# A change to a kernel

A Trainium2 kernel in raw Bass. Each change is traced through the code before it is run; then its result is given, and at the end why.

## The inputs

From the reference program:

~~~python
D_MODEL = 1024
BATCH = 1
SEQ = 256
DEPTH = 2
N_MIXERS = 2
N_POOL_GROUPS = 4
POOL_GROUP = D_MODEL // N_POOL_GROUPS
POOL_WINDOWS = (2, 4, 8, 16)
N_HEADS = 16
QK_NOPE = 64
QK_ROPE = 32
V_HEAD = 64
Q_LORA = D_MODEL // 4
KV_LORA = D_MODEL // 8
ROPE_THETA = 10000.0
D_FF = 11 * D_MODEL // 4
Q_BLOCK = 128
EPS = 1e-6
N_MOD = 9
N_POOL_LAYERS = (DEPTH + 1) // 2
N_MLA_LAYERS = DEPTH // 2
ATTN_SCALE = (QK_NOPE + QK_ROPE) ** -0.5
DEPTH_2 = 1
N_HEADS_A = 8
N_KV_HEADS_A = 2
HEAD_DIM_A = 64
IDX_HEADS = 8
IDX_DIM = 64
TOPK_MAX = 256
CONV_CH = 512
CONV_WIDTH = 31
N_MEM = 256
MEM_HEADS = 4
MEM_HEAD_DIM = 128
N_BRANCHES = 3
N_GROUPS = 4
EXPERTS_PER_GROUP = 8
N_EXPERTS = N_GROUPS * EXPERTS_PER_GROUP
TOP_K_INNER = 2
D_FF_EXPERT = 256
IN_COLS = sum(SPLIT_SIZES)
_drawn_inputs = setup_inputs
def setup_inputs(seed=0):
    out = dict(first_inputs(seed))
    for name, value in second_inputs(seed + 1).items():
        if name != "x":
            out[name + "_2"] = value
    return out
def setup_inputs(seed=0):
    import zlib
    import numpy as np
    out = dict(_drawn_inputs(seed))
    spreads = {}
    factors = {'pool_b': 2.883,
     'mla_q_norm': 4.269,
     'g_mix_2': 3.305,
     'b_gate_2': 8.0,
     'g_qa_2': 8.0,
     'g_ka_2': 8.0,
     'g_idx_k_2': 5.437,
     'conv_b_2': 8.0,
     'ln_g_2': 15.05,
     'ln_b_2': 37.712,
     'g_mem_2': 8.0,
     'g_qm_2': 8.0,
     'g_km_2': 8.0,
     'b_rg_2': 64.0,
     'b_re_2': 58.167,
     'g_ffn_2': 7.681}
    for name, (base, spread) in spreads.items():
        noise = np.random.default_rng([zlib.crc32(name.encode()), seed]).standard_normal(out[name].shape)
        drawn = base * np.exp(spread * noise) if base else spread * noise
        out[name] = __import__('jax').numpy.asarray(drawn.astype(out[name].dtype))
    for name, factor in factors.items():
        out[name] = (out[name] * factor).astype(out[name].dtype)
    return out
~~~

## The kernel

This version passes the check below. Parts that the changes do not touch are left out, as marked.

~~~python
from contextlib import ExitStack
import numpy as np
import concourse.bass as bass
from concourse import mybir
F32 = mybir.dt.float32
F32R = mybir.dt.float32r
I32 = mybir.dt.int32
AF = mybir.ActivationFunctionType
ALU = mybir.AluOpType
AX_X = mybir.AxisListType.X
P = 128
T = 2
S = 256
D = 1024
KD = D // P
# ... lines 16 to 18 left out
NRAW = 6
NUNIT = 6
NADA = 3
NFF = 11
# ... lines 23 to 28 left out
CONVW = 31
YB = [[0, 1], [2, 3]]
AB = [4, 5]
# ... lines 32 to 39 stand in the diff
ADA_AT.update({(1, 0, _b): _left.pop(0) for _b in range(2, 5)})
ADA_GAP[1, 0] = [_left.pop(0) for _ in range(2)]
ADA_MLA = [_left.pop(0) for _ in range(3)]
ADA_DVE = list(ADA_AT.values())
assert not _left
# ... lines 45 to 47 left out
    def put(self, *name):
        self.n += 1
        if name:
            self.same(*name)
        return 1
# ... lines 53 to 67 left out
class Engine:
# ... lines 69 to 72 left out
        self.later, self.rate, self.after = Later(), 1.5, None
        self.holder = {}
    def wait_ge(self, sem, value):
        if value > self.top.get(sem.name, 0):
            self.e.wait_ge(sem, value)
            self.top[sem.name] = value
    def own(self):
        self.wait_ge(self.sem, self.values.n)
    def frees(self, bank, sem, values, *name):
        self.holder[bank] = (sem, values, name)
    def take(self, bank):
        if bank in self.holder:
            sem, values, name = self.holder[bank]
            self.wait_ge(sem, values(*name))
# ... lines 87 to 90 left out
class Later:
    def __init__(self):
        self.steps, self.left = [], 0.0
    def add(self, step, name=None):
        self.steps.append([step, next(step), name])
    def one(self):
        step, weight, name = self.steps[0]
        weight = next(step, None)
        if weight is None:
            self.steps.pop(0)
# ... lines 101 to 107 left out
    def flush(self, name=None):
        while self.steps and (name is None or any(s[2] == name for s in self.steps)):
            self.one()
        self.left = 0.0
def plan(I):
    chunks, units = [], []
    def rows(key, w, k0, kk, c0, n, conv=True):
        v = w.rearrange("(k p) n -> p k n", p=P)[:, k0:k0 + kk, c0:c0 + n]
        chunks.append((key, [(v, 0)], kk, n, conv))
    def block(key, w, c0, n, K=KD):
        for k0 in range(0, K, 4):
            rows(key, w, k0, 4, c0, n)
    def wide(key, w, r0):
        v = w[r0:r0 + 256, :].rearrange("(k p) n -> p k n", p=P)
        chunks.append((key, [(v, 0)], 2, D, True))
# ... lines 123 to 125 left out
    def ffn(i, s):
        w = I["ffn_w_in"][i, s].rearrange("(k p) (g n) -> p k g n", p=P, g=2)
        for b in range(NFF):
            for k0 in (0, 4):
                pieces = [(w[:, k0:k0 + 4, g, b * 256:(b + 1) * 256], g * 256) for g in (0, 1)]
                chunks.append((("fi", i, s, b), pieces, 4, 512, True))
            if b:
                wide(("fo", i, s, b - 1), I["ffn_w_out"][i, s], (b - 1) * 256)
        wide(("fo", i, s, NFF - 1), I["ffn_w_out"][i, s], (NFF - 1) * 256)
    for a in ADA_ORDER[:4]:
        ada(*a)
# ... lines 137 to 145 stand in the diff
    for a in ADA_GAP[0, 1]:
        ada(*a)
    ffn(1, 0)
# ... lines 149 to 152 left out
    for nm in ("mla_w_uk", "mla_w_uv"):
        chunks.append(((nm,), [(I[nm].rearrange("a c h d -> c a (h d)"), 0)], 1, 1024, False))
    for k in range(2):
        v = I["mla_w_uq"][0].rearrange("(k p) h d -> p k (h d)", p=P)[:, k:k + 1, :]
        chunks.append((("uq",), [(v, 0)], 1, 1536, False))
# ... lines 158 to 162 left out
    for c0, n in PROJ:
        block(("pj",), I["w_in_2"][0], c0, n)
# ... lines 165 to 173 left out
    for _ in range(2):
# ... lines 175 to 179 left out
        main = main or len(chunks)
    for m, (key, pieces, kk, n, conv) in enumerate(chunks):
        if conv:
            units += [(m, h, kk // 2, n) for h in range(2)]
    return chunks, units, main
def build(nc, I, out_ap):
    ctx = ExitStack()
    with ctx:
# ... lines 188 to 191 left out
        pe_done, act_done, dve_done = sem("pe_done"), sem("act_done"), sem("dve_done")
        tp, ta, tv = Values(), Values(), Values()
        PS = ctx.enter_context(nc.psum_tensor("banks", [P, 8, 512], F32))
        PB = [PS[:, i, :] for i in range(8)]
# ... lines 196 to 200 left out
        hh = sb("hh", [P, KD, S], F32R)
        hl = sb("hl", [P, KD, S], F32R)
        Gs = sb("Gs", [P, 3, D])
        G = [Gs[:, i, :] for i in range(3)]
# ... lines 205 to 210 left out
        full = sb("full", [P, 2, 512])
# ... lines 212 to 215 left out
        st = sb("st", [P, 280])
# ... lines 217 to 221 left out
        sum4 = sb("sum4", [P, P])
# ... lines 223 to 243 left out
        xn = Arena()(T, D)
# ... lines 245 to 260 left out
        def col(nm, k):
            return cc[:, where[nm] + k:where[nm] + k + 1]
# ... lines 263 to 265 left out
        zT = A(KD, S)
        rc = A(4, S)
        pbb = A(D)
        psb = A(D)
        mrow = xn
# ... lines 271 to 308 left out
        dg = [v[:, t, h * P:(h + 1) * P] for v in (mask, score) for t in range(T) for h in range(2)]
# ... lines 310 to 324 left out
        chunks, units, main_chunks = plan(I)
# ... lines 326 to 329 left out
        ring = [sem(f"ring{i}") for i in range(NRAW)]
        ada_ring = [sem(f"ada_ring{i}") for i in range(NADA)]
        landed, fills = [], [0] * NRAW
# ... lines 333 to 343 left out
        def take_raw(eng, key):
            m = eng.chunk_at
            k, pieces, kk, n, conv = chunks[m]
            assert k[:len(key)] == key and not conv, (k, key)
            eng.chunk_at += 1
            return m, raw[m % NRAW][:, 0:kk * n].rearrange("p (k n) -> p k n", n=n)
        def stream(sp, lo, hi):
            for m in range(lo, hi):
                if m >= NRAW:
                    if chunks[m - NRAW][4]:
                        sp.wait_ge(dve_done, tv("lo", unit_of[m - NRAW, 1]))
                    else:
                        sp.wait_ge(pe_done, tp("raw", m - NRAW))
                key, pieces, kk, n, conv = chunks[m]
                slot = raw[m % NRAW][:, 0:kk * n].rearrange("p (k n) -> p k n", n=n)
                for v, c0 in pieces:
                    sp.e.dma_start(slot[:, :, c0:c0 + v.shape[-1]], v).then_inc(ring[m % NRAW], 16)
# ... lines 361 to 366 left out
        def split_high(act, upto):
            while may_split(act, upto):
# ... lines 369 to 371 left out
                act.wait_ge(ring[m % NRAW], landed[m])
                if u >= NUNIT:
                    act.wait_ge(pe_done, tp("used", u - NUNIT))
                act.e.activation(uh[r][:, 0:w], raw[m % NRAW][:, h * w:(h + 1) * w], AF.Copy).then_inc(
# ... lines 376 to 412 left out
        def linear(pe, key, K, lhi, llo, ready, banks, first=True, last=True, mid=None, tiles=T, done=None):
# ... lines 414 to 443 left out
        def loaded(name):
            if name not in L:
                L[name] = sem(f"load_{name}")
            return L[name]
        def keep_busy(pe, b, n):
            pe.take(b)
            pe.wait_ge(loaded("ident"), 16)
            pe.wait_ge(loaded("sum4"), 16)
            for _ in range(n):
                pe.e.matmul(PB[b][:, 0:P], ident[:, :], sum4[:, :], start=True, stop=True)
        def skip_raw(eng, key):
            take_raw(eng, key)
        def idle(*weights):
            for w in weights:
                yield w
        def ada_parts_pe(pe, a, b):
# ... lines 460 to 468 left out
            for k in range(KD):
                m, w = got[k // 4]
                g = (k + 1) % 4
                pe.wait_ge(ring[m % NRAW], landed[m])
# ... lines 473 to 485 left out
        def ada_total_pe(pe, a, b, buf):
            pe.wait_ge(act_done, ta("ada_c", a))
            pe.wait_ge(loaded("sum4"), 16)
            pe.take(b)
            pe.e.matmul(PB[b], sum4[:, :], buf, start=True, stop=True).then_inc(pe_done, tp.put("ada_t", a))
            pe.frees(b, dve_done, tv, "ada_e", a)
        def ada_end_dve(dve, a, b):
            i, j = a
            s, kind, half = i * 3 + j // 6, (j // 2) % 3, j % 2
            dve.wait_ge(pe_done, tp("ada_t", a))
            if kind == 2:
                g = G[s % 3][:, half * 512:half * 512 + 512]
                dve.wait_ge(loaded(f"G{s}"), 16)
                dve.e.scalar_tensor_tensor(g, PB[b], 1.0, g, ALU.add, ALU.mult).then_inc(
                    dve_done, tv.put("ada_e", a))
                return
            d = full[:, 1, :].rearrange("p (a b) -> p a b", b=P)
            dst = ab[:, s, 1 - kind, half * 4:half * 4 + 4]
            dve.own()
            dve.e.tensor_tensor(d, PB[b].rearrange("p (a b) -> p a b", b=P),
                                ident[:, :].unsqueeze(1).to_broadcast([P, 4, P]), ALU.mult).then_inc(
                dve_done, tv.put())
            dve.own()
            dve.e.tensor_reduce(dst, d, AX_X, ALU.add).then_inc(dve_done, tv.put())
            if kind == 1:
                gc_ = ngc[:, i * 48 + (s % 3) * 16 + half * 4:i * 48 + (s % 3) * 16 + half * 4 + 4]
                dve.own()
                dve.e.scalar_tensor_tensor(dst, dst, 1.0, gc_, ALU.add, ALU.mult).then_inc(dve_done, tv.put())
            tv.same("ada_e", a)
# ... lines 515 to 533 left out
        def ada_sums_dve(dve, a):
            n, r = ADA_DVE.index(a), a[0] * 18 + a[1]
            buf = acc[n % 2]
            for k in range(KD):
# ... lines 538 to 541 left out
                if k == 0:
                    dve.wait_ge(act_done, ta("sc"))
                    if n >= 2:
                        dve.wait_ge(pe_done, tp("ada_t", ADA_DVE[n - 2]))
# ... lines 546 to 558 left out
        def ada_sum_pe(pe, w, a, b):
# ... lines 560 to 562 left out
            pe.e.matmul(PB[b], ones[:, :], acc[ADA_DVE.index(a) % 2], start=True, stop=True).then_inc(
# ... lines 564 to 591 left out
        def rstd_act(act, q, c):
            act.wait_ge(dve_done, tv("v", q))
            act.e.activation(st[:, 160:160 + c], st[:, 128:128 + c], AF.Sqrt).then_inc(act_done, ta.put("root", q))
        def squares_act(act, dst, src, *name, junk=full[:, :, :].rearrange("p a b -> p (a b)")):
            act.own()
            act.e.activation(junk, src, AF.Square, accum_out=dst).then_inc(act_done, ta.put(*name))
# ... lines 598 to 602 left out
        def diag_dve(dve, q):
# ... lines 604 to 606 left out
            for t in range(T):
                dve.e.tensor_scalar(dgx[t], ident[:, :], st[:, 6 + t:7 + t], None, ALU.mult).then_inc(
                    dve_done, tv.put("dg", q, t))
        def turn_pe(pe, q, K, src, ready, bk=(4, 5, 6, 7), diag=False, last=("tl",), by=None):
            ready()
            pe.wait_ge(loaded("ident"), 16)
            for g in range(K // 2):
                b = bk[g % 4]
                pe.take(b)
                for k in range(2):
                    for t in range(T):
                        o = PB[b][:, k * S + t * P:k * S + (t + 1) * P]
                        if diag:
                            mm = pe.e.matmul(o, src(t, 2 * g + k), dgx[t], start=True, stop=True)
                        else:
                            mm = pe.e.transpose(o, src(t, 2 * g + k), ident[:, :])
                mm.then_inc(pe_done, tp.put("T", q, g))
                sem_, values = by or (dve_done, tv)
                pe.frees(b, sem_, values, last[0], q, g)
# ... lines 626 to 629 left out
        def plain_act(act, q, K, dst, bk=(4, 5, 6, 7)):
            for g in range(K // 2):
                act.wait_ge(pe_done, tp("T", q, g))
                act.e.activation(dst[:, 2 * g:2 * g + 2, :], bank_parts(bk[g % 4]), AF.Copy).then_inc(
                    act_done, ta.put("th", q, g))
        def plain_dve(dve, q, K, dst_h, dst_l, bk=(4, 5, 6, 7)):
# ... lines 636 to 640 left out
        def scaled_act(act, q, K, dst):
            for g in range(K // 2):
                act.wait_ge(dve_done, tv("tf", q, g))
                act.e.activation(dst[:, 2 * g:2 * g + 2, :], full_parts(g), AF.Copy).then_inc(
                    act_done, ta.put("th", q, g))
                split_high(act, act.unit_at + g + 1)
# ... lines 647 to 650 left out
        def scaled_dve(dve, q, K, dst_h, dst_l, scale, bias, bk=(4, 5, 6, 7)):
            for g in range(K // 2):
                dve.wait_ge(pe_done, tp("T", q, g))
                dve.own()
                for k in range(2):
                    tf = dve.e.tensor_scalar(full_parts(g)[:, k, :], bank_parts(bk[g % 4])[:, k, :], scale(2 * g + k),
                                             bias(2 * g + k), ALU.mult, ALU.add)
                    tf.then_inc(dve_done, tv.put())
                tv.same("tf", q, g)
                if g:
                    low_dve(dve, q, g - 1, dst_h, dst_l)
                split_low(dve, dve.unit_at + g + 1)
            low_dve(dve, q, K // 2 - 1, dst_h, dst_l)
        def parts_ready(pe, q):
            return lambda k: pe.wait_ge(dve_done, tv("tl", q, k // 2))
        def pre_pe(pe, s, gap=()):
            def ready():
                pe.wait_ge(dve_done, tv("dg", s, 1))
            pe.later.flush()
            gap_totals_pe(pe, gap)
            if s:
                keep_busy(pe, AB[1], 12)
            turn_pe(pe, s, KD, lambda t, k: x[:, t, k * P:(k + 1) * P], ready, diag=True, last=("tf",))
            keep_busy(pe, 0, 5)
        def pre_act(act, s, gap=(), first=False):
            act.later.flush()
            if not first:
                diag_act(act, s, lambda t: act.wait_ge(dve_done, tv("x", s - 1, t)))
            gap_copies_act(act, gap)
            scaled_act(act, s, KD, hh)
        def pre_dve(dve, s, gap=(), first=False):
            dve.later.flush()
            if not first:
                diag_dve(dve, s)
            gap_totals_dve(dve, gap)
            scaled_dve(dve, s, KD, hh, hl, lambda k: ab[:, s, 0, k:k + 1], lambda k: ab[:, s, 1, k:k + 1])
        def post_act(act, s, *name):
            act.wait_ge(loaded("sum4"), 16)
            act.e.activation(st[:, 258:259], sum4[:, 0:1], AF.Sqrt).then_inc(act_done, ta.put())
            act.wait_ge(pe_done, tp(*name))
            squares_act(act, st[:, 4:5], ypsum2(0), "sq", s, 0)
            act.wait_ge(dve_done, tv("mul", s, 1))
            squares_act(act, st[:, 5:6], ypsum2(1), "sq", s, 1)
            rstd_act(act, ("post", s), T)
        def post_dve(dve, s, weight, *name):
            dve.wait_ge(pe_done, tp(*name))
            dve.own()
            dve.e.tensor_tensor(xn[:, 1, :], ypsum2(1), G[s % 3], ALU.mult).then_inc(dve_done, tv.put("mul", s, 1))
            dve.wait_ge(act_done, ta("sq", s, 0))
            dve.e.tensor_tensor(xn[:, 0, :], ypsum2(0), G[s % 3], ALU.mult).then_inc(dve_done, tv.put("mul", s, 0))
            dve.wait_ge(act_done, ta("sq", s, 1))
            update_dve(dve, s, weight)
        def update_dve(dve, s, weight):
            rstd_dve(dve, ("post", s), st[:, 6:8], st[:, 4:6], D, weight)
            dve.own()
            for t in range(T):
                dve.e.scalar_tensor_tensor(x[:, t, :], xn[:, t, :], st[:, 6 + t:7 + t], x[:, t, :], ALU.mult,
                                           ALU.add).then_inc(dve_done, tv.put("x", s, t))
        def y_frees(pe, *name):
# ... lines 710 to 716 stand in the diff
                for f in range(2):
                    for t in range(T):
                        mm = pe.e.transpose(PB[6][:, f * S + t * P:f * S + (t + 1) * P],
                                            ug[b % 2][:, t, f * P:(f + 1) * P], ident[:, :])
                mm.then_inc(pe_done, tp.put("gT", q, b))
                pe.frees(6, dve_done, tv, "gl", q, b)
            def outp(b):
                n = b % 2
                linear(pe, down(b), 2, lambda k, t: gT_h[n][:, k, t * P:(t + 1) * P],
                       lambda k, t: gT_l[n][:, k, t * P:(t + 1) * P],
                       lambda k: pe.wait_ge(dve_done, tv("gl", q, b)), YB, first=(b == 0), last=(b == nb - 1),
                       done=("out", q, b))
            for b in range(nb):
                linear(pe, up(b), KD, lh, ll, ready, [[AB[0]], [AB[1]]],
                       mid=(lambda b=b: spread(b - 1)) if b else None, done=("h", q, b))
                for t in range(T):
                    pe.frees(AB[t], dve_done, tv, "ug", q, b, t)
                if b:
# ... lines 735 to 742 stand in the diff
                    act.wait_ge(pe_done, tp("out", q, b - 2))
                act.e.activation(gT_h[b % 2][:, :, :], PB[6][:, :].rearrange("p (a b) -> p a b", b=S),
                                 AF.Copy).then_inc(act_done, ta.put("gh", q, b))
            for b in range(nb):
                units_act(act, up(b), KD, mid=(lambda b=b: spread(b - 1)) if b else None)
                act.wait_ge(pe_done, tp("h", q, b))
                if b:
                    act.wait_ge(dve_done, tv("ug", q, b - 1, 1))
                for t in range(T):
                    act.e.activation(sg[:, t, :], PB[AB[t]][:, 0:256], AF.Silu).then_inc(
                        act_done, ta.put("silu", q, b, t))
                if b:
# ... lines 755 to 762 stand in the diff
                dve.e.tensor_tensor(gT_l[n][:, :, :], PB[6][:, :].rearrange("p (a b) -> p a b", b=S),
                                    gT_h[n][:, :, :].bitcast(F32), ALU.subtract).then_inc(
                    dve_done, tv.put("gl", q, b))
            for b in range(nb):
                units_dve(dve, up(b), KD, mid=(lambda b=b: spread(b - 1)) if b else None)
                if b >= 2:
                    dve.wait_ge(pe_done, tp("gT", q, b - 2))
                for t in range(T):
                    dve.wait_ge(act_done, ta("silu", q, b, t))
                    o, u = ug[b % 2][:, t, :], PB[AB[t]][:, 256:512]
                    if combine:
                        mul = dve.e.scalar_tensor_tensor(o, sg[:, t, :], comb[:, t, b:b + 1], u, ALU.mult, ALU.mult)
                    else:
                        mul = dve.e.tensor_tensor(o, sg[:, t, :], u, ALU.mult)
                    mul.then_inc(dve_done, tv.put("ug", q, b, t))
                if b:
# ... lines 779 to 784 stand in the diff
        def down_key(i, s):
# ... lines 786 to 792 stand in the diff
                    pe.later.add(ada_sum_pe(pe, 1.3, ADA_AT[i, s, b - 1], 7))
                if (i, s, b) in ADA_AT:
# ... lines 795 to 804 stand in the diff
                    act.later.add(idle(1.3))
                if (i, s, b) in ADA_AT:
# ... lines 807 to 815 stand in the diff
                    dve.later.add(end_step_dve(dve, 1.3, ADA_AT[i, s, b - 1], 7))
                if (i, s, b) in ADA_AT:
# ... lines 818 to 824 stand in the diff
                ada_parts_pe(pe, a, 6 + n)
        def gap_skip(eng, pieces):
# ... lines 827 to 830 left out
        def start_pe(pe):
# ... lines 832 to 837 left out
            for n, a in enumerate(ADA_ORDER[:4]):
                ada_parts_pe(pe, a, n)
            for n, a in enumerate(ADA_ORDER[:4]):
# ... lines 841 to 845 left out
        def start_act(act):
# ... lines 847 to 849 left out
            for n, a in enumerate(ADA_ORDER[:4]):
# ... lines 851 to 853 left out
        def start_dve(dve):
# ... lines 855 to 858 left out
            for n, a in enumerate(ADA_ORDER[:4]):
                ada_skip(dve, a)
                ada_end_dve(dve, a, n)
# ... lines 862 to 866 left out
        def mem_norm_act(act):
            yield 0.5
            act.wait_ge(loaded("mem"), 16)
            squares_act(act, st[:, 8:9], mrow[:, 0, :], junk=mem_junk)
            yield 0.5
            squares_act(act, st[:, 9:10], mrow[:, 1, :], "memsq", junk=mem_junk)
            yield 1.0
            rstd_act(act, "mem", T)
            yield 0.7
            yield 0.7
        def mem_norm_dve(dve):
            yield 0.5
            yield 0.5
            yield 1.0
            dve.wait_ge(act_done, ta("memsq"))
            rstd_dve(dve, "mem", st[:, 10:12], st[:, 8:10], D)
            for t in range(T):
                yield 0.7
                dve.own()
# ... lines 886 to 902 stand in the diff
            units_act(act, ("kv",), KD)
            act.wait_ge(pe_done, tp("k"))
            for t in range(T):
                act.e.activation(KM[:, t, :], PB[4 + t], AF.Copy).then_inc(act_done, ta.put("k", t))
            units_act(act, ("kv",), KD)
            act.wait_ge(pe_done, tp("v"))
# ... lines 909 to 962 stand in the diff
                dve.own()
                for k in range(2):
                    kk = 2 * g + k
# ... lines 966 to 974 stand in the diff
                for i in range(g + 1):
                    sh = 1 << i
# ... lines 977 to 983 left out
                z = zT[:, 2 * g:2 * g + 2, :]
                dve.own()
                dve.e.tensor_tensor(z, src[:, :, o:o + S], rc[:, g:g + 1, :].to_broadcast([P, 2, S]),
                                    ALU.mult).then_inc(dve_done, tv.put())
# ... lines 988 to 1007 stand in the diff
            s = sin.unsqueeze(1).to_broadcast([P, nh, half])
            a, b = (v_[:, 0:nh * half].rearrange("p (h d) -> p h d", d=half) for v_ in tmp)
# ... lines 1010 to 1018 left out
        class Heads:
            def __init__(self, q, nh, hd, vd, q_row, k_row, kshare, v_row, o_row, scale, pr, pT, masked=False):
# ... lines 1021 to 1024 left out
                self.m2 = [st[:, 96:98], st[:, 98:100]]
                self.sums, self.rs = st[:, 64:64 + 2 * nh], st[:, 224:224 + 2 * nh]
        def heads_pe(pe, A, ready):
            q, hd, vd = A.q, A.hd, A.vd
            def zero(h):
                ready()
                pe.take(6)
# ... lines 1032 to 1037 left out
            def one(h):
                i, b = h % 2, AB[h % 2]
                pe.wait_ge(act_done, ta("qk", q, h))
                pe.take(b)
# ... lines 1042 to 1049 left out
            def two(h):
                i = h % 2
                pe.wait_ge(act_done, ta("exp", q, h))
                pe.take(7)
# ... lines 1054 to 1059 left out
            def three(h):
                i = h % 2
                pe.wait_ge(act_done, ta("pT", q, h))
                for t in range(T):
                    b, c0 = YB[t][h * vd // 512], h * vd % 512
# ... lines 1065 to 1112 left out
        def heads_dve(dve, A, extra=None):
# ... lines 1114 to 1138 left out
            for t in range(T):
                for hb in range((A.nh * vd + 511) // 512):
                    dve.e.tensor_tensor(
                        A.o_row(t)[:, hb * n0:(hb + 1) * n0, :], PB[YB[t][hb]].rearrange("p (h d) -> p h d", d=vd),
                        rv[:, hb * n0:(hb + 1) * n0, t:t + 1].to_broadcast([P, n0, vd]), ALU.mult).then_inc(
# ... lines 1144 to 1151 left out
        def mla_pe(pe):
# ... lines 1153 to 1168 left out
            for n, nm in enumerate(("mla_w_uk", "mla_w_uv")):
                m, w = take_raw(pe, (nm,))
                pe.wait_ge(ring[m % NRAW], landed[m])
# ... lines 1172 to 1185 left out
            for t in range(T):
                for c in range(3):
                    b = QB[t][c]
                    pe.take(b)
                    for k in range(2):
                        m, w = wq[k]
                        pe.wait_ge(ring[m % NRAW], landed[m])
# ... lines 1193 to 1204 left out
            turn_pe(pe, "mo", KD, xn_part, lambda: pe.wait_ge(dve_done, tv("o", "mla", 1, 1)))
# ... lines 1206 to 1249 left out
        def mla_dve(dve):
# ... lines 1251 to 1274 left out
            for t in range(T):
# ... lines 1276 to 1278 left out
                dve.e.tensor_copy(krv[:, t, :, 64:96], lat[:, t, 384:416].unsqueeze(1).to_broadcast([P, 16, 32])).then_inc(
# ... lines 1280 to 1468 left out
        def taps_act(act, taps, n):
            for i, (k, j) in taps.some(n):
# ... lines 1471 to 1473 left out
                act.e.activation(dg[i % 8], ident[:, :], AF.Copy, scale=cw[:, k, j:j + 1]).then_inc(
                    act_done, ta.put("dg", i))
        def taps_pe(pe, taps, n):
            for i, (k, j) in taps.some(n):
                pe.wait_ge(act_done, ta("dg", i))
# ... lines 1479 to 1504 left out
        def branch_dve(dve, g, taps=None):
            units_dve(dve, ("br",), 4)
            for c in range(2):
                dve.wait_ge(pe_done, tp("br", g))
                dve.wait_ge(act_done, ta("gate", g, c, 1))
                for t in range(T):
                    o = gate_place(g, c, t)
                    dve.own()
                    dve.e.tensor_tensor(o, o, PB[YB[t][c]], ALU.mult).then_inc(dve_done, tv.put("br", g, t, c))
# ... lines 1514 to 1519 left out
        def mix_pe(pe):
            keep_busy(pe, AB[1], 32)
            turn_pe(pe, "mix", KD, lambda t, k: x[:, t, k * P:(k + 1) * P], lambda: pe.wait_ge(dve_done, tv("dg", "mix", 1)),
                    diag=True, last=("tf",))
# ... lines 1524 to 1560 left out
            turn_pe(pe, "oa", 4, om_part, lambda: pe.wait_ge(dve_done, tv("o", "qa", 1, 0)))
# ... lines 1562 to 1571 left out
            turn_pe(pe, "om", 4, om_part, lambda: pe.wait_ge(dve_done, tv("o", "qm", 1, 0)))
# ... lines 1573 to 1585 left out
            turn_pe(pe, "ln", 4, om_part, lambda: pe.wait_ge(dve_done, tv("ln", 1)), last=("lnf",), by=(act_done, ta))
# ... lines 1587 to 1593 left out
        def mix_act(act):
# ... lines 1595 to 1654 left out
            for g in range(2):
                act.wait_ge(pe_done, tp("T", "ln", g))
                for k in range(2):
                    act.e.activation(full_parts(g)[:, k, :], bank_parts(4 + g)[:, k, :], AF.Silu,
                                     bias=col("ln_b_2", 2 * g + k), scale=col("ln_g_2", 2 * g + k)).then_inc(
# ... lines 1660 to 1667 left out
        def mix_dve(dve):
# ... lines 1669 to 1711 left out
            for t in range(T):
# ... lines 1713 to 1717 left out
                dve.e.tensor_copy(st[:, 50 + t:51 + t], s2[:, 1:2]).then_inc(dve_done, tv.put())
# ... lines 1719 to 1743 left out
        def first_of(dve, dst, v, mx, n):
# ... lines 1745 to 1747 left out
            dve.e.tensor_tensor(dst, dst, tie[:, 8 - n:8].unsqueeze(1).to_broadcast([P, T, n]), ALU.mult).then_inc(
# ... lines 1749 to 1808 left out
        def route_dve(dve):
# ... lines 1810 to 1821 left out
            dve.e.tensor_tensor(lg, PB[2][:, 0:72].rearrange("p (t n) -> p t n", n=36),
                                rbias.unsqueeze(1).to_broadcast([P, T, 36]), ALU.add).then_inc(dve_done, tv.put("lg"))
# ... lines 1824 to 1831 left out
            for t in range(T):
                dve.e.tensor_tensor(p4[:, t, :, :], lg[:, t, 4:36].rearrange("p (g e) -> p g e", e=8),
                                    oh[:, t, :].unsqueeze(2).to_broadcast([P, 4, 8]), ALU.mult).then_inc(
# ... lines 1835 to 1877 left out
            for t in range(T):
                dve.e.tensor_tensor(comb[:, t, :].rearrange("p (g e) -> p g e", e=8),
                                    o1[:, t, :].unsqueeze(1).to_broadcast([P, 4, 8]),
                                    oh[:, t, :].unsqueeze(2).to_broadcast([P, 4, 8]), ALU.mult).then_inc(
# ... lines 1882 to 1916 left out
        def gathered_act(act, g, q, b=7):
            act.wait_ge(pe_done, tp("gather", g, q))
            if g >= 2:
                act.wait_ge(pe_done, tp("up", 8 * g - 9))
# ... lines 1921 to 1958 left out
        def y_act(act, g):
            bk = 2 * (g % 2)
            act.wait_ge(pe_done, tp("down", 8 * g + 7))
            if g:
                act.wait_ge(pe_done, tp("scatter", g - 1, 1, 1))
            act.e.activation(ysb, PS[:, bk:bk + 2, :].rearrange("p a b -> p (a b)"), AF.Copy).then_inc(
# ... lines 1965 to 1982 left out
        def experts_pe(pe):
# ... lines 1984 to 1991 left out
            def outp(b):
                i, g = b % 2, b // 8
                bk = 2 * (g % 2)
                linear(pe, ("md", b), 2, lambda k, t: gT_h[i][:, k, 0:P], lambda k, t: gT_l[i][:, k, 0:P],
                       lambda k: pe.wait_ge(dve_done, tv("uel", b)), [[bk, bk + 1]], first=(b % 8 == 0),
                       last=(b % 8 == 7), tiles=1, done=("down", b))
# ... lines 1998 to 2011 left out
                       mid=(lambda: spread(b - 1)) if b else None, tiles=1, done=("up", b))
# ... lines 2013 to 2021 left out
        def experts_act(act):
            def spread(b):
                act.wait_ge(pe_done, tp("ueT", b))
                if b >= 2:
                    act.wait_ge(pe_done, tp("down", b - 2))
# ... lines 2027 to 2033 left out
            for b in range(32):
# ... lines 2035 to 2040 left out
                act.wait_ge(pe_done, tp("up", b))
# ... lines 2042 to 2050 left out
        def experts_dve(dve):
# ... lines 2052 to 2080 left out
            dve.later.flush()
# ... lines 2082 to 2093 left out
        def dense_pe(pe):
            dense_start(pe)
            ffn_pe(pe, "dense", 32, mu_key, md_key, lambda k: pe.wait_ge(dve_done, tv("dense")), nothing)
        def dense_act(act):
            dense_start(act)
            act.e.activation(hh[:, :, :], hf, AF.Copy).then_inc(act_done, ta.put("dense"))
            ffn_act(act, "dense", 32, mu_key, md_key, nothing)
        def dense_dve(dve):
            dense_start(dve)
            dve.wait_ge(act_done, ta("dense"))
            dve.e.tensor_tensor(hl[:, :, :], hf, hh[:, :, :].bitcast(F32), ALU.subtract).then_inc(
                dve_done, tv.put("dense"))
            ffn_dve(dve, "dense", 32, mu_key, md_key, nothing, combine=True)
# ... lines 2107 to 2110 left out
        def too_many(eng):
            eng.wait_ge(dve_done, tv("flag"))
            return eng.e.value_load(flag[0:1, 0:1], min_val=0, max_val=1) == 1
# ... lines 2114 to 2120 stand in the diff
            gap_parts_pe(pe, ADA_GAP[0, 1])
            sub_ffn_pe(pe, 1, 0, gap=ADA_GAP[0, 1])
            gap_parts_pe(pe, ADA_GAP[1, 0])
            mla_pe(pe)
            sub_ffn_pe(pe, 1, 1, gap=ADA_MLA[1:])
# ... lines 2126 to 2130 left out
            assert pe.chunk_at == len(chunks)
        def scalar(e):
            act = Engine(e, act_done, ta, main_units)
            act.e.dma_start(stk1, I["norm_g"].rearrange("i m (k p) -> (i m k) p", p=P)).then_inc(loaded("norm_g"), 16)
# ... lines 2135 to 2141 stand in the diff
            gap_skip(act, ADA_GAP[0, 1])
            post_act(act, 2, "out", 2, NFF - 1)
            sub_ffn_act(act, 1, 0, gap=ADA_GAP[0, 1])
            gap_skip(act, ADA_GAP[1, 0])
            post_act(act, 3, "out", 3, NFF - 1)
            mla_act(act)
            sub_ffn_act(act, 1, 1, gap=ADA_MLA[1:])
            post_act(act, 5, "out", 5, NFF - 1)
            mix_act(act)
            route_act(act)
            experts_act(act)
            with act.e.If(too_many(act)):
                dense_act(act)
# ... lines 2155 to 2161 stand in the diff
            gap_skip(dve, ADA_GAP[0, 1])
            post_dve(dve, 2, 0.5, "out", 2, NFF - 1)
            sub_ffn_dve(dve, 1, 0, gap=ADA_GAP[0, 1])
            gap_skip(dve, ADA_GAP[1, 0])
            post_dve(dve, 3, 0.5, "out", 3, NFF - 1)
            mla_dve(dve)
            sub_ffn_dve(dve, 1, 1, gap=ADA_MLA[1:])
            post_dve(dve, 5, 0.5, "out", 5, NFF - 1)
# ... lines 2170 to 2174 left out
        def gpsimd(e):
# ... lines 2176 to 2178 left out
            def gate_norm(s):
                load(f"G{s}", G[s % 3], I["norm_g"][s // 3, 2 * (s % 3) + 1:2 * (s % 3) + 2, :].to_broadcast([P, D]))
            for nm, rows in SMALL:
                load("small", stk2[where[nm]:where[nm] + rows, :], I[nm].rearrange("a (k p) -> (a k) p", p=P))
            pool.wait_ge(ring[7 % NRAW], landed[7])
# ... lines 2184 to 2186 left out
                ada_load_pool(pool, 0, c)
            pool.wait_ge(pe_done, tp("T", 0, 3))
            load("mem", mrow, I["mem_2"][0].rearrange("(t p) n -> p t n", p=P))
# ... lines 2190 to 2206 stand in the diff
            pool.wait_ge(dve_done, tv("x", 2, 1))
            gate_norm(5)
# ... lines 2209 to 2212 left out
            for i, nm in enumerate(("g_qa_2", "g_ka_2", "g_idx_k_2")):
                load("gains", gqk[:, i:i + 1, :], I[nm].unsqueeze(0).to_broadcast([P, 1, 64]))
            for i, nm in enumerate(("g_qm_2", "g_km_2")):
                load("gains", gqm[:, i, :], I[nm].to_broadcast([P, 128]))
# ... lines 2217 to 2224 left out
            load("g_ffn", grow, I["g_ffn_2"].to_broadcast([P, D]))
# ... lines 2226 to 2228 left out
            load("moe", rbias[:, 0:4], I["b_rg_2"].to_broadcast([P, 4]))
            load("moe", rbias[:, 4:36], I["b_re_2"].to_broadcast([P, 32]))
            load("moe", tie, I["tie_c"].to_broadcast([P, 8]))
            load("moe", tri, I["tri_c"].rearrange("p (a b) -> p a b", b=P))
            load("moe", iota, I["iota_c"].to_broadcast([P, P]))
        def sync(e):
# ... lines 2235 to 2238 left out
            sp.e.dma_start(sum4[:, :], I["sum4_c"]).then_inc(loaded("sum4"), 16)
# ... lines 2240 to 2244 left out
            with sp.e.If(too_many(sp)):
                dense_start(sp)
                stream(sp, main_chunks, len(chunks))
# ... lines 2248 to 2304 left out
~~~

## The check

Each version is built for the chip and then run in the instruction-level simulator with its race detector on. The run must end, and the outputs must be finite and agree with the reference within bounds. A version can fail by a data race, a semaphore race, a deadlock, NaN or inf, wrong values, a read of memory that it has not written, or a refusal by the build. The simulator fills memory that was never written with NaN and refuses most reads of bytes that still belong to an earlier tile. The race detector takes semaphore waits and drains, with what follows from them, as order. Queue order serves between TensorE's matmuls and transposes, except in the row-tile case below; on another engine it does not order a compute instruction's write after an earlier compute instruction's read, whatever the distance. It also counts as data races, when nothing orders them, two engines on one PSUM bank and 32-partition quadrant, reads included; two matmuls from different row tiles of one tiling mode into one bank and quadrant; and two Pool instructions in which different Q7 cores both read or both write the same 16 partitions, the cores being counted from each operand's start partition. A wait on an engine's compute instruction covers its earlier compute instructions. Most reads of SBUF or PSUM bytes last written under another tensor's name are refused, padding included.

## Change 1, to the kernel above

~~~diff
--- before.py
+++ after.py
@@ -32,8 +32,8 @@
 ADA_ORDER = [(i, j) for i in range(2) for j in range(18)]
 _left = ADA_ORDER[4:]
 ADA_AT, ADA_GAP = {}, {}
-ADA_AT.update({(0, 0, _b): _left.pop(0) for _b in range(8)})
-ADA_POOL = [_left.pop(0) for _ in range(4)]
+ADA_AT.update({(0, 0, _b): _left.pop(0) for _b in range(10)})
+ADA_POOL = [_left.pop(0) for _ in range(2)]
 ADA_GAP[0, 0] = [_left.pop(0) for _ in range(2)]
 ADA_AT.update({(0, 1, _b): _left.pop(0) for _b in range(8)})
 ADA_GAP[0, 1] = [_left.pop(0) for _ in range(2)]
@@ -137,9 +137,9 @@
     ffn(0, 0)
     for b in range(2):
         block(("kv",), I["w_mem_kv_2"][0], b * 512, 512)
+    chunks.append((("pw",), [(I["pool_w"][0].rearrange("g (k p) n -> p (g k) n", p=P), 0)], 8, 256, False))
     for a in ADA_POOL:
         ada(*a)
-    chunks.append((("pw",), [(I["pool_w"][0].rearrange("g (k p) n -> p (g k) n", p=P), 0)], 8, 256, False))
     for a in ADA_GAP[0, 0]:
         ada(*a)
     ffn(0, 1)
@@ -710,7 +710,7 @@
             for t in range(T):
                 for b in YB[t]:
                     pe.frees(b, dve_done, tv, *name)
-        def ffn_pe(pe, q, nb, up, down, ready, between):
+        def ffn_pe(pe, q, nb, up, down, ready, between, tail=None):
             def spread(b):
                 pe.wait_ge(dve_done, tv("ug", q, b, 1))
                 pe.take(6)
@@ -735,8 +735,10 @@
                     outp(b - 1)
                 between(b)
             spread(nb - 1)
+            if tail is not None:
+                tail()
             outp(nb - 1)
-        def ffn_act(act, q, nb, up, down, between):
+        def ffn_act(act, q, nb, up, down, between, tail=None):
             def spread(b):
                 act.wait_ge(pe_done, tp("gT", q, b))
                 if b >= 2:
@@ -755,8 +757,10 @@
                     units_act(act, down(b - 1), 2)
                 between(b)
             spread(nb - 1)
+            if tail is not None:
+                tail()
             units_act(act, down(nb - 1), 2)
-        def ffn_dve(dve, q, nb, up, down, between, combine=False):
+        def ffn_dve(dve, q, nb, up, down, between, combine=False, tail=None):
             def spread(b):
                 n = b % 2
                 dve.wait_ge(act_done, ta("gh", q, b))
@@ -779,6 +783,8 @@
                     units_dve(dve, down(b - 1), 2)
                 between(b)
             spread(nb - 1)
+            if tail is not None:
+                tail()
             units_dve(dve, down(nb - 1), 2)
         def up_key(i, s):
             return lambda b: ("fi", i, s, b)
@@ -786,7 +792,7 @@
             return lambda b: ("fo", i, s, b)
         def nothing(b):
             return None
-        def sub_ffn_pe(pe, i, s, gap=(), between=nothing):
+        def sub_ffn_pe(pe, i, s, gap=(), between=nothing, tail=None):
             q = i * 3 + 2 * s
             def side(b):
                 if (i, s, b - 1) in ADA_AT:
@@ -795,10 +801,10 @@
                     pe.later.add(idle(*SUM_STEPS))
                 between(b)
             pre_pe(pe, q, gap)
-            ffn_pe(pe, q, NFF, up_key(i, s), down_key(i, s), parts_ready(pe, q), side)
+            ffn_pe(pe, q, NFF, up_key(i, s), down_key(i, s), parts_ready(pe, q), side, tail)
             y_frees(pe, "x", q, 0)
             pe.later.flush()
-        def sub_ffn_act(act, i, s, gap=(), between=nothing, first=False):
+        def sub_ffn_act(act, i, s, gap=(), between=nothing, first=False, tail=None):
             q = i * 3 + 2 * s
             def side(b):
                 if (i, s, b - 1) in ADA_AT:
@@ -807,9 +813,9 @@
                     act.later.add(idle(*SUM_STEPS))
                 between(b)
             pre_act(act, q, gap, first)
-            ffn_act(act, q, NFF, up_key(i, s), down_key(i, s), side)
+            ffn_act(act, q, NFF, up_key(i, s), down_key(i, s), side, tail)
             act.later.flush()
-        def sub_ffn_dve(dve, i, s, gap=(), between=nothing, first=False):
+        def sub_ffn_dve(dve, i, s, gap=(), between=nothing, first=False, tail=None):
             q = i * 3 + 2 * s
             def side(b):
                 if (i, s, b - 1) in ADA_AT:
@@ -818,7 +824,7 @@
                     dve.later.add(ada_sums_dve(dve, ADA_AT[i, s, b]))
                 between(b)
             pre_dve(dve, q, gap, first)
-            ffn_dve(dve, q, NFF, up_key(i, s), down_key(i, s), side)
+            ffn_dve(dve, q, NFF, up_key(i, s), down_key(i, s), side, tail=tail)
             dve.later.flush()
         def gap_parts_pe(pe, pieces):
             for n, a in enumerate(pieces):
@@ -886,17 +892,26 @@
                 dve.e.tensor_scalar(mrow[:, t, :], mrow[:, t, :], st[:, 10 + t:11 + t], None, ALU.mult).then_inc(
                     dve_done, tv.put("mem", t))
         MEM_STEPS = (0.5, 0.5, 1.0, 0.7, 0.7)
+        def mem_turn_pe(pe):
+            pe.later.flush()
+            turn_pe(pe, "mem", KD, lambda t, k: mrow[:, t, k * P:(k + 1) * P],
+                    lambda: pe.wait_ge(dve_done, tv("mem", 1)), bk=(4, 5, 7, 6), last=("tf",))
+        def mem_turn_act(act):
+            act.later.flush()
+            scaled_act(act, "mem", KD, hh)
+        def mem_turn_dve(dve):
+            dve.later.flush()
+            scaled_dve(dve, "mem", KD, hh, hl, lambda k: col("g_mem_2", k), lambda k: 0.0, bk=(4, 5, 7, 6))
         def kv_pe(pe):
-            turn_pe(pe, "mem", KD, lambda t, k: mrow[:, t, k * P:(k + 1) * P],
-                    lambda: pe.wait_ge(dve_done, tv("mem", 1)), last=("tf",))
             ready = parts_ready(pe, "mem")
             linear(pe, ("kv",), KD, lh, ll, ready, [[4], [5]], done=("k",))
+            turn_pe(pe, 1, KD, lambda t, k: x[:, t, k * P:(k + 1) * P], lambda: pe.wait_ge(dve_done, tv("dg", 1, 1)),
+                    bk=(0, 1, 2, 3), diag=True, last=("tf",))
             linear(pe, ("kv",), KD, lh, ll, ready, [[6], [7]], done=("v",))
             for t in range(T):
                 pe.frees(4 + t, act_done, ta, "k", t)
                 pe.frees(6 + t, act_done, ta, "v", t)
         def kv_act(act):
-            scaled_act(act, "mem", KD, hh)
             act.wait_ge(dve_done, tv("tl", "mem", 3))
             post_act(act, 0, "out", 0, NFF - 1)
             diag_act(act, 1, lambda t: act.wait_ge(dve_done, tv("x", 0, t)))
@@ -909,54 +924,43 @@
             for t in range(T):
                 act.e.activation(VM[:, t, :], PB[6 + t], AF.Copy).then_inc(act_done, ta.put("v", t))
         def kv_dve(dve):
-            scaled_dve(dve, "mem", KD, hh, hl, lambda k: col("g_mem_2", k), lambda k: 0.0)
             post_dve(dve, 0, 0.5, "out", 0, NFF - 1)
             diag_dve(dve, 1)
             dve.e.memset(hp[:, :, 0:8], 0.0).then_inc(dve_done, tv.put())
             dve.e.memset(hp[:, :, 264:272], 0.0).then_inc(dve_done, tv.put())
             units_dve(dve, ("kv",), KD)
             units_dve(dve, ("kv",), KD)
-        POOL_BANKS = (4, 5, 7, 6)
+        POOL_BANKS = (4, 5)
         def pool_pe(pe):
-            turn_pe(pe, 1, KD, lambda t, k: x[:, t, k * P:(k + 1) * P], lambda: pe.wait_ge(dve_done, tv("dg", 1, 1)),
-                    bk=(0, 1, 2, 3), diag=True, last=("tf",))
+            m, w = take_raw(pe, ("pw",))
             for n, a in enumerate(ADA_POOL):
                 ada_parts_pe(pe, a, POOL_BANKS[n])
-            m, w = take_raw(pe, ("pw",))
-            pe.wait_ge(loaded("pool"), 48)
+            pe.wait_ge(dve_done, tv("pb"))
+            for b in range(4):
+                pe.take(b)
+                pe.e.matmul(PB[b], sum4[0:1, :], pbb[0:1, (b % 2) * 512:(b % 2) * 512 + 512], start=True, stop=False)
             for g in range(4):
-                if g == 2:
+                if g == 1:
                     for n, a in enumerate(ADA_POOL):
                         ada_total_pe(pe, a, POOL_BANKS[n], START_BUFS[n])
+                pe.wait_ge(dve_done, tv("z", g))
                 for t in range(T):
-                    b, c0 = YB[t][g // 2], (g % 2) * 256
-                    if g % 2 == 0:
-                        pe.take(b)
-                    pe.e.matmul(PB[b][:, c0:c0 + 256], sum4[0:1, :], pbb[0:1, g * 256:g * 256 + 256],
-                                start=True, stop=False)
-                    pe.wait_ge(dve_done, tv("z", g))
-                    pe.wait_ge(ring[m % NRAW], landed[m])
+                    o = PB[YB[t][g // 2]][:, (g % 2) * 256:(g % 2) * 256 + 256]
                     for k in range(2):
-                        mm = pe.e.matmul(PB[b][:, c0:c0 + 256], zT[:, 2 * g + k, t * P:(t + 1) * P], w[:, 2 * g + k, :],
-                                         start=False, stop=(k == 1))
+                        mm = pe.e.matmul(o, zT[:, 2 * g + k, t * P:(t + 1) * P], w[:, 2 * g + k, :],
+                                         start=False, stop=(g % 2 == 1 and k == 1))
             mm.then_inc(pe_done, tp.put("raw", m))
             tp.same("pool")
-            for t in range(T):
-                for h in range(2):
-                    pe.frees(YB[t][h], dve_done, tv, "yp", t, h)
+            y_frees(pe, "x", 1, 0)
             gap_parts_pe(pe, ADA_GAP[0, 0])
         def pool_act(act):
+            skip_raw(act, ("pw",))
             for n, a in enumerate(ADA_POOL):
                 ada_skip(act, a)
                 ada_copy_act(act, a, POOL_BANKS[n], START_BUFS[n])
-            skip_raw(act, ("pw",))
             gap_skip(act, ADA_GAP[0, 0])
-            act.wait_ge(loaded("sum4"), 16)
-            act.e.activation(st[:, 258:259], sum4[:, 0:1], AF.Sqrt).then_inc(act_done, ta.put())
-            for t in range(T):
-                act.wait_ge(dve_done, tv("yp", t, 1))
-                squares_act(act, st[:, 4 + t:5 + t], xn[:, t, :], "sq", 1, t)
-            rstd_act(act, ("post", 1), T)
+            act.wait_ge(dve_done, tv("ada_e", ADA_POOL[-1]))
+            post_act(act, 1, "pool")
         def pool_dve(dve):
             for g in range(4):
                 dve.wait_ge(pe_done, tp("T", 1, g))
@@ -966,9 +970,9 @@
                     dve.e.tensor_scalar(hp[:, kk, 8:264], bank_parts(g)[:, k, :], ab[:, 1, 0, kk:kk + 1],
                                         ab[:, 1, 1, kk:kk + 1], ALU.mult, ALU.add).then_inc(dve_done, tv.put())
                 tv.same("tf", 1, g)
+            m, w = take_raw(dve, ("pw",))
             for a in ADA_POOL:
                 ada_skip(dve, a)
-            skip_raw(dve, ("pw",))
             dve.wait_ge(loaded("pool"), 48)
             for g in range(4):
                 src, n = hp[:, 2 * g:2 * g + 2, :], 272
@@ -988,20 +992,17 @@
                 dve.own()
                 dve.e.tensor_tensor(z, z, hp[:, 2 * g:2 * g + 2, 8:264], ALU.subtract).then_inc(
                     dve_done, tv.put("z", g))
-                if g == 2:
-                    for n, a in enumerate(ADA_POOL):
-                        ada_end_dve(dve, a, POOL_BANKS[n])
+                if g == 0:
+                    dve.wait_ge(ring[m % NRAW], landed[m])
+                    for gg in range(4):
+                        ww, pp = w[:, 2 * gg:2 * gg + 2, :], psb[:, gg * 256:gg * 256 + 256]
+                        dve.e.tensor_tensor(ww, ww, pp.unsqueeze(1).to_broadcast([P, 2, 256]), ALU.mult).then_inc(
+                            dve_done, tv.put())
+                    dve.e.tensor_tensor(pbb[0:1, :], pbb[0:1, :], psb[0:1, :], ALU.mult).then_inc(dve_done, tv.put("pb"))
+            for n, a in enumerate(ADA_POOL):
+                ada_end_dve(dve, a, POOL_BANKS[n])
             gap_skip(dve, ADA_GAP[0, 0])
-            dve.wait_ge(pe_done, tp("pool"))
-            for t in range(T):
-                for h in range(2):
-                    dve.e.tensor_tensor(xn[:, t, h * 512:(h + 1) * 512], PB[YB[t][h]], psb[:, h * 512:(h + 1) * 512],
-                                        ALU.mult).then_inc(dve_done, tv.put("yp", t, h))
-            for t in range(T):
-                dve.wait_ge(act_done, ta("sq", 1, t))
-                dve.own()
-                dve.e.tensor_tensor(xn[:, t, :], xn[:, t, :], G[1], ALU.mult).then_inc(dve_done, tv.put())
-            update_dve(dve, 1, 1.0)
+            post_dve(dve, 1, 1.0, "pool")
         def rope_dve(dve, v, nh, half, cos, sin, tmp):
             x1, x2 = v[:, :, 0:half], v[:, :, half:2 * half]
             c = cos.unsqueeze(1).to_broadcast([P, nh, half])
@@ -2114,7 +2115,8 @@
         def tensor(e):
             pe = Engine(e, pe_done, tp, main_units)
             start_pe(pe)
-            sub_ffn_pe(pe, 0, 0, between=lambda b: pe.later.add(idle(*MEM_STEPS)) if b == 5 else None)
+            sub_ffn_pe(pe, 0, 0, tail=lambda: mem_turn_pe(pe),
+                       between=lambda b: pe.later.add(idle(*MEM_STEPS)) if b == 5 else None)
             kv_pe(pe)
             pool_pe(pe)
             sub_ffn_pe(pe, 0, 1, gap=ADA_GAP[0, 0])
@@ -2135,7 +2137,8 @@
             for t in range(T):
                 act.e.dma_start(x[:, t, :], I["x"][0, t * P:(t + 1) * P, :]).then_inc(loaded(f"x{t}"), 16)
             start_act(act)
-            sub_ffn_act(act, 0, 0, between=lambda b: act.later.add(mem_norm_act(act)) if b == 5 else None, first=True)
+            sub_ffn_act(act, 0, 0, tail=lambda: mem_turn_act(act),
+                        between=lambda b: act.later.add(mem_norm_act(act)) if b == 5 else None, first=True)
             kv_act(act)
             pool_act(act)
             sub_ffn_act(act, 0, 1, gap=ADA_GAP[0, 0])
@@ -2155,7 +2158,8 @@
         def vector(e):
             dve = Engine(e, dve_done, tv, main_units)
             start_dve(dve)
-            sub_ffn_dve(dve, 0, 0, between=lambda b: dve.later.add(mem_norm_dve(dve)) if b == 5 else None, first=True)
+            sub_ffn_dve(dve, 0, 0, tail=lambda: mem_turn_dve(dve),
+                        between=lambda b: dve.later.add(mem_norm_dve(dve)) if b == 5 else None, first=True)
             kv_dve(dve)
             pool_dve(dve)
             sub_ffn_dve(dve, 0, 1, gap=ADA_GAP[0, 0])
@@ -2190,17 +2194,17 @@
             gate_norm(1)
             pool.wait_ge(dve_done, tv("cc"))
             gate_norm(2)
-            for n in range(1, 8):
+            for n in range(1, 10):
                 for c in range(2):
                     ada_load_pool(pool, n, c)
-            pool.wait_ge(dve_done, tv("ada_e", ADA_DVE[7]))
+            pool.wait_ge(dve_done, tv("ada_e", ADA_DVE[9]))
             load("pool", rc, I["rc_c"].rearrange("g n -> (g n)").unsqueeze(0).to_broadcast([P, 4 * S])
                  .rearrange("p (g n) -> p g n", n=S))
             load("pool", pbb[0:1, :], I["pool_b"].rearrange("a g n -> a (g n)"))
             load("pool", psb, I["pool_scale"].to_broadcast([P, D]))
             pool.wait_ge(dve_done, tv("x", 0, 1))
             gate_norm(3)
-            pool.wait_ge(dve_done, tv("yp", 1, 1))
+            pool.wait_ge(pe_done, tp("pool"))
             ada_loads_pool(pool, 0, 1)
             pool.wait_ge(dve_done, tv("x", 1, 1))
             gate_norm(4)
~~~

### Trace

1. Hunks in order.
   - ADA tables: FFN (0,0) carries 10 ada pieces instead of 8, and `ADA_POOL` 2 instead of 4.
   - `plan`: chunk `pw` moves in front of the `ADA_POOL` chunks.
   - `ffn_*`, `sub_ffn_*`: a `tail` call between `spread(nb - 1)` and the last down projection.
   - `mem_turn_*`: the "mem" transpose (xn to hh/hl, banks 4,5,7,6, buffer `full`) leaves `kv_*` and runs as the tail.
   - `kv_pe`: the transpose for sub-layer 1 (banks 0-3) moves between the two kv linears.
   - `pool_*`: bias matmuls are 512 wide, `w`, `pbb` are scaled by `psb` on VectorE, and `post_act`/`post_dve` replace the "yp" path.
   - Pool queue: ada loads 1..9, a wait on `ADA_DVE[9]`, and "yp" becomes pe "pool".

2. Piece counts. `_left` starts with 32. Old use was 8+4+2, new use is 10+2+2, both 14, so `assert not _left` is unaffected. FFN (0,0) gets j=4..13, the pool j=14,15, the gap 16,17. For j=12,13: s=2, kind=0, so `dst = ab[:, 2, 1, ...]`, not a G write. For j=14,15: kind=1, with `ngc`. For j=16,17: kind=2, G[2], guarded by `loaded("G2")`. NFF=11, so `side(10)` adds the sum and end of b=9, the last piece. It is emitted.

3. Chunk order. `pw` = m, ADA_POOL = m+1..m+4 (two chunks a piece, from `got[k // 4]`), gap m+5..m+8. Does any engine take in another order? `pool_pe` calls `take_raw` first, `pool_act` calls `skip_raw` first, `pool_dve` calls `take_raw` before `ada_skip`. All agree. Can the late release of `pw` hang the ring? Chunk m+6 waits on `tp("raw", m)`, and m+6 is a gap chunk read by `gap_parts_pe` after that increment. The ADA_POOL chunks fit in the other five slots. No cycle.

4. Early mem transpose, banks. Bank 4 is held by `ug 0,10,0`, bank 5 by `ug 0,10,1`, bank 7 by the last ada sum, flushed by `pe.later.flush()`, bank 6 by `gl 0,10`. `turn_pe` takes each. The DVE `gl` comes in `spread(10)`, before the DVE tail, and waits for the ACT read `gh`. The ACT silu reads are covered because `ug` waits on `silu`. Four groups use four banks once each, so PE never needs a `tf` inside the turn. `scaled_dve` receives the same bk tuple, and g=2 reads bank 7 on both sides.

5. Early mem transpose, SBUF. hh/hl were read by the up linears, the last being `h 0,10`. ACT writes hh after `tf mem g`, which follows `T mem g`, a later PE instruction; matmuls complete in program order, as the Trainium skill's TensorE page states. `outp(10)` reads gT_h[0]/gT_l[0], not hh. xn: PE reads mrow before `out 0,10`, and `post_dve` writes xn only after that value. `full`: `ada_end_dve` of piece 9 is flushed on DVE first, and mem_norm uses `mem_junk`. `squares_act` of `post_act(0)` rewrites `full` after `tv("tl", "mem", 3)`, a wait that stays in `kv_act`. The column `g_mem_2` comes from cc, whose DVE "cc" value the Pool queue already waits for before ada loads 1 onward, and those feed DVE sums long before the tail.

6. Can the tail hang? ACT `split_high(act, unit_at + g + 1)` reaches at most unit_at+4, needing "used" of unit_at-2. Preceding units are two of fo 9, then fi 10; PE has run `outp(9)` and up(10) before `spread(10)`. Satisfied without `outp(10)`. At the flushes PE needs the DVE sums, and DVE reaches them before `gl`. The internals of `may_split` are left out.

7. `kv_pe`: the kv linears need ACT/DVE splits, those of the v linear in part after `post_*` and `diag_*`, which wait only on `out 0,10`, already issued. The transpose then waits `dg 1,1`; banks 0-3 are held by `x 0,0`, produced. The v linear writes 6,7. DVE reads banks 0-3 only after `T 1 g`. No loop through the transpose is found.

8. Pool matmuls. DVE: after `z 0`, `dve.wait_ge(ring[m % NRAW], landed[m])`, four in-place multiplies of `w`, then `pbb`, incrementing as "pb". Is `w` read by PE before scaling or landing? PE waits `tv("pb")`, which covers the four earlier DVE instructions and, through them, the ring wait and `loaded("pool")` 48. `w[:, 2 * gg:2 * gg + 2, :]` gets psb columns gg*256..: correct. Operands are SBUF and dtype-consistent with the old psb product; pbb partition 0 meets psb partition 0.
   Bias: b=0,2 use columns 0..511, b=1,3 use 512..1023. Banks are YB=[[0,1],[2,3]], so bank 1 is tile 0 upper half: right. start=True over 512 columns clears the bank and sets every bit; all 16 products use start=False and add. This also avoids a second clear in one bank. The flag stop comes only at g odd, k=1; the Trainium skill says last_mm has no observable effect. g=0 goes to column 0, g=1 to 256, g=3 to 256 of banks 1,3.

9. The K=1 bias beside K=128 products in one bank: different row tiles of one mode? Both start at row 0, one small tile and one full array, hence not two row positions of one mode.

10. Slot release. `tp.put("raw", m)` is on the last matmul, which follows all DVE writes through "pb", so the next DMA into the slot is ordered. The ring semaphore gains no further increment before that, so DVE's wait on it cannot be met by another chunk.

11. `post_act(1)`. Its junk is `full`; DVE `ada_end_dve` of j=14,15 writes full[:,1]. `act.wait_ge(dve_done, tv("ada_e", ADA_POOL[-1]))` orders them. ACT squares read banks 0,1 while DVE reads 2,3, then they swap through `mul 1,1` and `sq 1,0`: disjoint banks. `y_frees("x", 1, 0)` is later than `sq 1,1` and both muls. The gap totals are kind 2 and leave `full` alone. st[:,4:6] was read by `update_dve(0)`, before that ada_e.

12. Pool queue: pe "pool" replaces yp. The ada buffers may share the arena with psb, rc, pbb, zT or hp (layout left out). DVE reads of psb/pbb end at "pb", of rc/hp at `z 3`, and PE waits both. START_BUFS are read by `ada_total_pe` before "pool". `yp` has no remaining user in printed lines. The constants load after `ada_e` of ADA_DVE[9], the last of the widened range(1, 10).

13. PE at g=1 waits ada_c from ACT, whose copies wait for parts already issued; DVE `ada_end_dve` moves after z 3 and needs only those totals. Nothing circular.

14. Forecast: no fault follows from the printed lines. The riskiest access is the in-place scaling of the raw `pw` slot, read by PE without its own ring wait; `pe.wait_ge(dve_done, tv("pb"))` closes it. Residual doubt lies in the left-out aliasing and `may_split`.

Verdict before the run: it passes the check (chance of passing: 83 in 100).

### Result

The version passed the check. It also gave the right result on a Trainium2 chip.

## Why change 1 passed

A near version failed with a data race:

~~~text
RaceCondition: Single-core race (core 0)
WRITE(full) without proper synchronization with prior op READ(full) which is DVE instruction #262, but this WRITE is only synchronized with DVE instructions through #259.
Prior Instruction I-13895 : DVE TensorReduce wait:S[dve_done]>=261 out=[dt.float32@ab_set+44:[[96, 128], [1, 4]]] in=[dt.float32@full_set+512:[[1024, 128], [128, 4], [1, 128]]] op=AluOpType.add axis=AxisListType.X  update:S[dve_done]++1
[cut]
~~~

From that version to this one:

~~~diff
--- before.py
+++ after.py
@@ -894,12 +894,12 @@
         MEM_STEPS = (0.5, 0.5, 1.0, 0.7, 0.7)
         def mem_turn_pe(pe):
-            pe.later.flush("mem")
+            pe.later.flush()
             turn_pe(pe, "mem", KD, lambda t, k: mrow[:, t, k * P:(k + 1) * P],
                     lambda: pe.wait_ge(dve_done, tv("mem", 1)), bk=(4, 5, 7, 6), last=("tf",))
         def mem_turn_act(act):
-            act.later.flush("mem")
+            act.later.flush()
             scaled_act(act, "mem", KD, hh)
         def mem_turn_dve(dve):
-            dve.later.flush("mem")
+            dve.later.flush()
             scaled_dve(dve, "mem", KD, hh, hl, lambda k: col("g_mem_2", k), lambda k: 0.0, bk=(4, 5, 7, 6))
         def kv_pe(pe):
@@ -2117,5 +2117,5 @@
             start_pe(pe)
             sub_ffn_pe(pe, 0, 0, tail=lambda: mem_turn_pe(pe),
-                       between=lambda b: pe.later.add(idle(*MEM_STEPS), "mem") if b == 5 else None)
+                       between=lambda b: pe.later.add(idle(*MEM_STEPS)) if b == 5 else None)
             kv_pe(pe)
             pool_pe(pe)
@@ -2139,5 +2139,5 @@
             start_act(act)
             sub_ffn_act(act, 0, 0, tail=lambda: mem_turn_act(act),
-                        between=lambda b: act.later.add(mem_norm_act(act), "mem") if b == 5 else None, first=True)
+                        between=lambda b: act.later.add(mem_norm_act(act)) if b == 5 else None, first=True)
             kv_act(act)
             pool_act(act)
@@ -2160,5 +2160,5 @@
             start_dve(dve)
             sub_ffn_dve(dve, 0, 0, tail=lambda: mem_turn_dve(dve),
-                        between=lambda b: dve.later.add(mem_norm_dve(dve), "mem") if b == 5 else None, first=True)
+                        between=lambda b: dve.later.add(mem_norm_dve(dve)) if b == 5 else None, first=True)
             kv_dve(dve)
             pool_dve(dve)
~~~

The easiest place to break is `full`, which several users share. The end of an ada piece of kind 0 or 1 writes and reads `full[:, 1, :]`. The mem turn writes `full_parts(g)`, and `squares_act` in `post_act(act, 0, ...)` uses `full` as its default junk. Before its first Square, the only DVE value that `kv_act` and `post_act` wait for is `tv("tl", "mem", 3)`, beside PE's `out 0,10`; the wait for `mul 0,1` comes after that Square and so cannot protect it.

The change moves the mem turn into the FFN tail, ahead of the FFN's final `dve.later.flush()`. `side(10)` has just queued the end of piece (0, 13), without a name. The bare `dve.later.flush()` in `mem_turn_dve` drains it first, so its reduce precedes `tl mem 3` and ScalarE's wait covers it.

The near version used `flush("mem")`, which stops once no step of that name is left. The ada end could stay queued behind the turn. The message fits: the reduce writes `ab_set+44`, and 2*16 + 8 + 4 = 44 is s=2, kind 0, half 1, that is j=13. It is DVE #262, while the unnamed writer is ordered only through #259. Likely #259 is the last `tl` and the writer is ScalarE's Square; the cut message prints neither.

The deciding rule is the checker's, from the message: a write must be ordered after an earlier read. In the kernel before the change the whole FFN, flush included, came before `scaled_dve`.

The trace in hindsight. Step 5 decided it: "`ada_end_dve` of piece 9 is flushed on DVE first", with ScalarE's junk write behind `tv("tl", "mem", 3)`. Step 14 ranked the `pw` scaling as riskiest instead; the near run shows that the flush was a real edge.

Step 7 is false in "which wait only on `out 0,10`". `kv_act` waits for `tl mem 3` before it calls `post_act`, `post_act` also waits for `mul 0,1` and the `v` value, `diag_act` for `x 0,t`, and `post_dve` for `sq 0,0` and `sq 0,1`. Its finding of no cycle stands.

Steps 6 and 12 rested partly on left-out lines (`may_split`, the arena layout), step 3 on the left-out `ada` chunk count, and step 9 on a guess about row tiles. The pass settles these for the simulator, and the separate chip run gave the right result.

To carry over. When work moves ahead of a deferred queue's final flush, list the steps still queued there, and check that the flush put in front drains each one that shares a scratch buffer with the moved work or with a reader or writer ordered only behind it. A flush by name can leave unnamed steps queued later.
